# A change to a kernel

A Trainium2 kernel in raw Bass. Each change is traced through the code before it is run; then its result is given, and at the end why.

## The inputs

From the reference program:

~~~python
D_MODEL = 1024
BATCH = 1
SEQ = 256
DEPTH = 1
ATTN_HEADS = 8
ATTN_KV_HEADS = 2
ATTN_GROUP = ATTN_HEADS // ATTN_KV_HEADS
ATTN_HEAD_DIM = 64
ATTN_WIDTH = ATTN_HEADS * ATTN_HEAD_DIM
KV_WIDTH = ATTN_KV_HEADS * ATTN_HEAD_DIM
WINDOW = 128
ATTN_BLOCK = 128
HGRN_HEADS = 4
HGRN_DK = 128
HGRN_DV = 128
HGRN_WIDTH = HGRN_HEADS * HGRN_DK
HGRN_V_WIDTH = HGRN_HEADS * HGRN_DV
HGRN_CHUNK = 32
N_BRANCHES = 2
IN_WIDTH = ATTN_WIDTH + 2 * KV_WIDTH + 2 * HGRN_WIDTH + 2 * HGRN_V_WIDTH + N_BRANCHES * D_MODEL
PEER_HEADS = 8
PEER_N_KEYS = 128
PEER_N_EXPERTS = PEER_N_KEYS * PEER_N_KEYS
PEER_KEY_DIM = 128
PEER_TOPK = 16
PEER_TOKEN_BLOCK = 128
EPS = 1e-6
MASK_VALUE = -1e30
N_MEM = 256
D_MIX = D_MODEL
D_A = D_MIX // 4
D_B = D_MIX // 4
D_C = D_MIX // 2
H_A = 4
H_B = 4
H_C = 4
DH_A = D_A // H_A
DH_B = D_B // H_B
DH_C = D_C // H_C
CHUNK = 128
CONV_B = 31
CONV_C = 4
CONV_F = 3
N_XHEADS = 4
DH_X = D_MODEL // N_XHEADS
D_FF = ((8 * D_MODEL // 3 + 255) // 256) * 256
def setup_inputs(seed=0):
    out = dict(first_inputs(seed))
    for name, value in second_inputs(seed + 1).items():
        if name != "x":
            out[name + "_2"] = value
    return out
def setup_inputs(seed=0):
    import zlib
    import numpy as np
    out = dict(_drawn_inputs(seed))
    spreads = {}
    factors = {'hgrn_lb_logits': 3.351,
     'norm_mix_g_2': 2.989,
     'b_igate_2': 64.0,
     'ln_a_g_2': 8.0,
     'ln_a_b_2': 8.0,
     'conv_b_b_2': 4.061,
     'gn_b_g_2': 8.0,
     'gn_b_b_2': 8.0,
     'conv_c_b_2': 3.574,
     'hn_c_g_2': 7.824,
     'skip_c_2': 8.0,
     'norm_x_g_2': 8.0,
     'norm_mem_g_2': 8.0,
     'norm_ffn_g_2': 11.962,
     'conv_f_b_2': 17.227,
     'final_g_2': 7.844}
    for name, (base, spread) in spreads.items():
        noise = np.random.default_rng([zlib.crc32(name.encode()), seed]).standard_normal(out[name].shape)
        drawn = base * np.exp(spread * noise) if base else spread * noise
        out[name] = __import__('jax').numpy.asarray(drawn.astype(out[name].dtype))
    for name, factor in factors.items():
        out[name] = (out[name] * factor).astype(out[name].dtype)
    return out
~~~

## The kernel

This version passes the check below. Parts that the changes do not touch are left out, as marked.

~~~python
from contextlib import ExitStack
import numpy as np
import concourse.bass as bass
from concourse import mybir
ALU = mybir.AluOpType
ACT = mybir.ActivationFunctionType
F32 = mybir.dt.float32
F32R = mybir.dt.float32r
BF16 = mybir.dt.bfloat16
F16 = mybir.dt.float16
U32 = mybir.dt.uint32
I32 = mybir.dt.int32
AX = mybir.AxisListType.X
P = 128
D = 1024
# ... lines 16 to 23 left out
NRAW = 4
NSPL = 3
OB = 8
OP = OB // 2
GATE_UP = 2.0 ** 15
NG = 32
NJ = P // NG
# ... lines 31 to 40 stand in the diff
    ("w_in_hi", 4),
    ("w_in_g", 16),
    ("w_ap", 4),
    ("w_hp", 4),
    ("w_out", 8),
    ("w_pq", 16),
    ("u", 128),
# ... lines 48 to 61 left out
KEEP = [
    ("ident", 128), ("g_mix", 8), ("g_ffn", 8), ("g_mix2", 8), ("g_x2", 8), ("g_mem2", 8), ("g_ffn2", 8),
    ("iota", 128), ("iota16", 16),
    ("cfw", 66), ("cfb", 22), ("pick", NG),
# ... lines 66 to 84 left out
BASE, NU = {}, 0
for _name, _k in STREAMS:
    BASE[_name] = NU
# ... lines 88 to 98 left out
        first[name] = len(last)
        for u in range(a, b, size):
            n[by] += 1
            last.append(BASE[name] + u + size - 1)
            freed.append((by, n[by]))
    return last, freed, first
PAIR_LAST, PAIR_FREED, PAIR = pair_table()
# ... lines 106 to 112 stand in the diff
    return BASE["w2_t"] + 6 <= slot < BASE["w2_t"] + 14
def low_table():
    out, n = [], {"lo_dve": 0, "lo_pool": 0}
    for i in range(NU):
        by = "lo_pool" if on_pool(i) else "lo_dve"
        n[by] += 1
        out.append((by, n[by]))
# ... lines 120 to 129 left out
U1_STEPS = (1,) * 13 + (2,)
SEMS = """
hi lo_dve lo_pool w acc0 acc1 acc2 ev_act ev_dve
n_sq n_sum n_rstd n_scaled n_scaled0 n_tr n_hi n_lo r_add r_part final half
sig lb_dve lb_act at_bias at_pe at_act at_dve hi_ev hg_pe hg_act hg_dve mg_sum mg_hi mg_lo
sc_pe sc_act rt_pe rt_act rt_dve g_og g_pe g_mul ca_hi ca_lo
wsT wg_hi wg_lo gr_pe gr_act gr_dve ma_pe ma_act ma_dve ma_pool mb_pe mb_act mb_dve mc_pe mc_act mc_dve
# ... lines 137 to 143 stand in the diff
        self.sem, self.n = sem, 0
    def __call__(self, ins):
        self.n += 1
        return ins.then_inc(self.sem, 1)
class Side:
    def __init__(self):
        self.lists, self.marks = [[], [], [], []], set()
# ... lines 151 to 166 left out
def build(nc, x, mem, wdram, keep_d, con0_d, con1_d, con2_d, keys_d, w2c_d, gf_d, gf2_d,
          gffn_d, utab, out):
    ctx = ExitStack()
    with ctx:
        def sb(name, n, dt=F32, c=ctx):
            return c.enter_context(nc.sbuf_tensor(name, [P, n], dt))
        def sem(name):
            return ctx.enter_context(nc.semaphore(name))
# ... lines 175 to 179 left out
        xres = sb("xres", 2048)
        hTh = sb("hTh", 2048, F32R)
        hTl = sb("hTl", 2048, F32R)
        small = sb("small", 256)
# ... lines 184 to 198 left out
            R1 = (sb("R1h", 4096, F32R, c), sb("R1l", 4096, F32R, c))
        with ExitStack() as c:
            A2 = sb("A2", 32768, c=c)
        with ExitStack() as c:
            R3 = (sb("R3h", 4096, F32R, c), sb("R3l", 4096, F32R, c))
            A3 = sb("A3", 24576, c=c)
        A4 = sb("A4", 8192)
# ... lines 206 to 212 stand in the diff
                             "s_mem", "s_out", "s_w0", "s_rest"))
        def pick(tile, at, table):
            def f(name, a=0, b=None):
                o, n = table[name]
                return tile[:, at + o + a:at + o + (n if b is None else b)]
            return f
        def t3(ap, a):
# ... lines 220 to 228 left out
        def a2(at, n):
            return A2[:, at:at + n]
# ... lines 231 to 234 left out
        K_ = pick(keep, 0, KOFF)
# ... lines 236 to 265 left out
        lbv = small[:, 16:20]
        omlb = small[:, 20:24]
        lbs = small[:, 24:48]
        ats = small[:, 64:96]
        decay = small[:, 128:160]
        mhalf = small[:, 250:251]
# ... lines 272 to 285 left out
        qT = t3(a2(11776, 4096), 16)
        sc_store = [a2(15872, 2048), a2(17920, 2048)]
        scw = a2(19968, 2048)
        cand = a2(22016, 2048)
        candw = a2(24064, 2048)
        oh2 = a2(28160, 2048)
        keys = a2(26112, 2048)
        val = a2(30208, 256)
        idx = a2(30464, 256)
        idxf = a2(30720, 256)
        best = a2(30976, 128)
        posu = a2(31104, 384)
        posf = a2(31488, 256)
        bex = scw[:, 256:384]
        sel_i = [scw[:, 0:128], scw[:, 128:256]]
        acts = t3(A2[:, 0:P * TD], P)
        hrep = a2(31744, 1024)
# ... lines 303 to 314 stand in the diff
            return t3((hTh, hTl)[part][:, :], 8)[:, n % 8, :]
        memx = a3(0, 2048)
        mscr = a3(2048, 2048)
        yT = two(sub(R3, 0, 2048), 8)
        mT = two(sub(R3, 2048, 4096), 8)
        assert 8192 + at0 + 2048 <= TD * 70 and 8192 + at0 + 4096 <= TD * 79
        C2 = pick(A3, 0, OFF2)
# ... lines 322 to 350 left out
        cols20 = small[:, 64:84]
        Rc, emc, wic = cols20[:, 0:8], cols20[:, 8:16], cols20[:, 16:20]
        hst = small[:, 84:132]
        hmv = t3(small[:, 132:148], 8)
        dn, hq, hs, hb = (small[:, o:o + 8] for o in (148, 156, 164, 208))
        stg = small[:, 176:208]
# ... lines 357 to 364 left out
        sx = small[:, 200:248]
# ... lines 366 to 375 left out
        def pe_program(e):
# ... lines 377 to 956 left out
            lin_T(BASE["u"], 62, hTv, KD, steps=U1_STEPS, c0=NG)
            side.drain()
            lin_T(BASE["u"] + 62, G_DENSE - 62, hTv, KD, c0=NG)
            side.lists[0] += [gates(0), gates(1)]
            lin_T(BASE["u"] + G_DENSE, P - G_DENSE, hTv, KD, c0=NG)
            for i in range(4):
                use(i)
            for n in range(128):
# ... lines 965 to 972 left out
                if m == 127:
                    e.wait_ge(s["pk_used"], 2 * NPK)
                    for h in range(2):
                        mm(banks[h][0:NG, :], K_("pick"), pk_acc[:, h * 512:(h + 1) * 512], False, False)
# ... lines 977 to 1055 left out
        def act_program(e):
# ... lines 1057 to 1059 left out
            def act(o, i, func, **kw):
                return e.activation(o, i, func, **kw)
            def hi(i):
# ... lines 1063 to 1067 left out
                act(W(i)[0], raw[i % NRAW][:, :], ACT.Copy).then_inc(s["hi"], 1)
            def squares(src, scratch, b, h):
                o = b * D + h * 512
                act(scratch[:, o:o + 512], src[:, o:o + 512], ACT.Square, scale=float(D ** -0.5),
                    accum_out=small[:, 4 * b + h:4 * b + h + 1]).then_inc(s["n_sq"], 1)
            def residual_squares(r, scratch, blocks=range(TB)):
                for b in blocks:
                    for h in range(2):
                        e.wait_ge(s["r_add"], 4 * r + 2 * b + h + 1)
                        squares(xres, scratch, b, h)
            def part_squares(r, scratch):
                for b, h, n in ((0, 0, 512), (0, 1, 512), (1, 0, 512), (1, 1, 256)):
# ... lines 1080 to 1084 left out
                    act(scratch[:, o:o + n], xres[:, o:o + n], ACT.Square, scale=float(D ** -0.5),
                        accum_out=small[:, 4 * b + h:4 * b + h + 1]).then_inc(s["n_sq"], 1)
            def scaled0(r, dst, n=4):
                e.wait_ge(s["n_rstd"], 2 * r + 1)
                for c in range(n):
                    act(dst[:, c * 256:c * 256 + 256], xres[:, c * 256:c * 256 + 256], ACT.Copy, scale=small[:, 2:3]
                        ).then_inc(s["n_scaled0"], 1)
            def norm_hi_tiles(j, gname, tiles=range(KD)):
                for k in tiles:
                    e.wait_ge(s["n_tr"], 8 * j + k + 1)
                    o = k // 4 * 256
                    act(hTv[0][:, k, :], banks[k % 4][:, o:o + 256], ACT.Copy, scale=K_(gname, k, k + 1)
                        ).then_inc(s["n_hi"], 1)
            def norm_hi(j, gname, dst, k2, bks=(0, 1, 2, 3)):
                e.wait_ge(s["n_tr"], 8 * j + 4 + k2 + 1)
                for kk in range(2):
                    k = 2 * k2 + kk
                    act(dst[0][:, k, :], banks[bks[k2]][:, kk * 256:(kk + 1) * 256], ACT.Copy,
                        scale=K_(gname, k, k + 1)).then_inc(s["n_hi"], 1)
# ... lines 1104 to 1123 left out
            def attention(blk):
# ... lines 1125 to 1130 left out
                for h in range((4, 3)[blk]):
                    act(Ev[:, h, :], Sv[:, h, :], ACT.Exp, bias=mx[:, h:h + 1], accum_out=sm_[:, h:h + 1])
                yield
                if blk:
                    for h in range(3, 6):
                        act(Ev[:, h, :], Sv[:, h, :], ACT.Exp, bias=mx[:, h:h + 1], accum_out=sm_[:, h:h + 1])
                    yield
                for h in range((4, 6)[blk], 8):
                    ins = act(Ev[:, h, :], Sv[:, h, :], ACT.Exp, bias=mx[:, h:h + 1], accum_out=sm_[:, h:h + 1])
# ... lines 1140 to 1144 left out
                for kv in range(2):
                    for a in range(blk + 1):
                        g = kv * (blk + 1) + a
                        e.wait_ge(s["at_pe"], p0 + 4 + g + 1)
                        act(pTv[kv][:, a, :, :], t3(banks[g][:, :], 4), ACT.Copy).then_inc(s["at_act"], 1)
                    yield
                e.wait_ge(s["at_pe"], p0 + 4 + 2 * (blk + 1) + 1)
                act(yaT[0][:, :, blk * P:(blk + 1) * P], t3(banks[(2, 0)[blk]][:, :], 4), ACT.Copy
                    ).then_inc(s["at_act"], 1)
                yield
            def hgrn():
# ... lines 1156 to 1164 left out
                act(h_kinv, h_b, ACT.Exp, scale=-1.0).then_inc(s["hg_act"], 1)
# ... lines 1166 to 1171 left out
                for b in range(TB):
                    e.wait_ge(s["hg_pe"], b + 3)
                    act(kdT[:, b], t3(banks[b][:, :], 4), ACT.Copy).then_inc(s["hg_act"], 1)
# ... lines 1175 to 1186 left out
                e.wait_ge(own.sem, own.n)
                act(h_b, h_b, ACT.Exp, scale=-0.5).then_inc(s["hg_act"], 1)
# ... lines 1189 to 1191 left out
                act(yhT[0].rearrange("p a b -> p (a b)"), yo, ACT.Copy).then_inc(s["hg_act"], 1)
# ... lines 1193 to 1216 left out
            def cut_acts(n):
# ... lines 1218 to 1222 left out
                act(cut(0, n)[:, NG:T], acts[:, n, :], ACT.Copy).then_inc(s["ca_hi"], 1)
# ... lines 1224 to 1236 left out
            def bridge():
# ... lines 1238 to 1240 left out
                for b in range(TB):
                    for h in range(2):
                        e.wait_ge(s["final"], 2 * b + h + 1)
                        squares(xres, scr3, b, h)
# ... lines 1245 to 1248 left out
            def gate_rows():
# ... lines 1250 to 1253 left out
                e.wait_ge(own.sem, own.n)
# ... lines 1255 to 1259 left out
                act(emm, mm_, ACT.Exp, scale=-1.0).then_inc(s["gr_act"], 1)
# ... lines 1261 to 1263 left out
            def mixer_a():
# ... lines 1265 to 1267 left out
                act(yT[0][:, 0:2, :], t3(vg, 2), ACT.Copy).then_inc(s["ma_act"], 1)
                side.marks.add("y_a")
                yield
            def mixer_b():
# ... lines 1272 to 1282 left out
                e.wait_ge(own.sem, own.n)
                act(conv_p, conv_p, ACT.Exp, scale=-0.5).then_inc(s["mb_act"], 1)
# ... lines 1285 to 1288 left out
                for j in range(2):
                    own(act(conv_o[:, j * T:(j + 1) * T], conv_o[:, j * T:(j + 1) * T], ACT.Silu,
                            bias=C2("gnb", j, j + 1), scale=C2("gng", j, j + 1)))
                e.wait_ge(own.sem, own.n)
                act(yT[0][:, 2:4, :], t3(conv_o, 2), ACT.Copy).then_inc(s["mb_act"], 1)
                side.marks.add("y_b")
                yield
            def mixer_c():
# ... lines 1297 to 1306 left out
                for q, dst in enumerate([qTm, kTm]):
                    for j in range(2):
                        e.wait_ge(s["mc_pe"], 2 * q + j + 1)
                        act(dst[:, 2 * j:2 * j + 2, :], t3(banks[2 * q + j][:, :], 2), ACT.Copy,
                            scale=float(np.float32(P ** -0.5)) if q == 0 else 1.0).then_inc(s["mc_act"], 1)
                    yield
                for b in range(TB):
                    e.wait_ge(s["mc_pe"], 5 + b)
                    act(vn1[:, b, :, 0:P], t3(banks[b][:, :], 4), ACT.Copy).then_inc(s["mc_act"], 1)
                e.wait_ge(s["mc_pe"], 7)
                act(knm, t3(banks[2][:, :], 4), ACT.Copy).then_inc(s["mc_act"], 1)
                for h in range(4):
                    act(xcv[:, h, :], xcv[:, h, :], ACT.Copy, scale=C2("skip", h, h + 1)).then_inc(s["mc_act"], 1)
                yield
                e.wait_ge(s["gr_dve"], 5)
                for h in range(4):
                    e.wait_ge(*((s["hd_pe"], 3), (s["hd_mask"], 1))[h // 2])
                    for c in range(2):
                        o = (h % 2) * 256 + c * P
                        ins = act(Em[:, h, c, :], banks[2 + h // 2][:, o:o + P], ACT.Exp, scale=-1.0,
# ... lines 1327 to 1329 left out
                for h in range(4):
                    e.wait_ge(s["hd_act"], h + 1)
                    act(ksc[:, h, :], knm[:, h, :], ACT.Copy, scale=Em[:, h, 0, P - 1:P]).then_inc(s["hd_act"], 1)
                yield
                for j in range(2):
                    e.wait_ge(s["hd_pe"], 4 + j)
                    act(cn[:, 2 * j:2 * j + 2, :], t3(banks[2 + j][:, 0:258], 2), ACT.Copy).then_inc(s["hd_act"], 1)
                yield
                for h in range(4):
                    e.wait_ge(s["hd_pe"], 6 + h)
                    act(comb[:, h, :], banks[h][:, 258:387], ACT.Copy, scale=wic[:, h:h + 1]).then_inc(s["hd_act"], 1)
# ... lines 1341 to 1344 left out
                for h in range(4):
                    act(hn[:, h, 0, :], banks[h][:, 0:P], ACT.Identity, scale=hs[:, h:h + 1], bias=hb[:, h:h + 1]
# ... lines 1347 to 1349 left out
                for j in range(2):
                    e.wait_ge(s["hd_dve"], 13 + j)
                    act(yT[0][:, 4 + 2 * j:6 + 2 * j, :], xcT[:, 2 * j:2 * j + 2, :], ACT.Copy).then_inc(s["hd_act"], 1)
# ... lines 1353 to 1355 left out
            def cross():
                for h2 in range(2):
                    while pair[0] - PAIR["w_xq"] < 2 * (h2 + 1):
                        yield
                    for b in range(TB):
# ... lines 1361 to 1363 left out
                        for q in range(2):
                            ins = act(p2[:, g, q, :], t3(banks[b][:, :], 2)[:, q, :], ACT.Exp, bias=nm[:, q:q + 1],
                                      scale=1.0 / 16.0, accum_out=sm_[:, q:q + 1])
                        ins.then_inc(s["cr_act"], 1)
                        yield
                    for b in range(TB):
                        e.wait_ge(s["cr_pe"], 6 * h2 + 3 + b)
                        act(pT2[:, :, 2 * h2:2 * h2 + 2, b * P:(b + 1) * P], t4(banks[2 + b][:, :], 2, 2), ACT.Copy
                            ).then_inc(s["cr_act"], 1)
                    yield
                    for i in range(2):
                        h = 2 * h2 + i
                        e.wait_ge(s["cr_pe"], 6 * h2 + 5 + i)
                        act(oT2[0][:, 2 * h:2 * h + 2, :], t3(banks[i][:, :], 2), ACT.Copy).then_inc(s["cr_act"], 1)
                        side.marks.add(f"o{h}")
                    yield
            def copy_to(dst, n0=0):
                return lambda n, pb: act(dst[:, n0 + n:n0 + n + 2, :], pb, ACT.Copy).then_inc(s["ev_act"], 1)
            for b, landed in enumerate([s_in, s_in2]):
                e.wait_ge(landed, 16)
                squares(xres, scr, b, 0)
            scaled0(0, scr, 2)
            e.wait_ge(s_w0, 16)
            act(W(0)[0][:, 0:512], raw[0][:, 0:512], ACT.Copy).then_inc(s["hi_half"], 1)
            e.wait_ge(s_raw[0], 16)
            act(W(0)[0][:, 512:UNIT], raw[0][:, 512:UNIT], ACT.Copy).then_inc(s["hi"], 1)
# ... lines 1390 to 1392 left out
            act(W(1)[0][:, 0:512], raw[1][:, 0:512], ACT.Copy).then_inc(s["hi_half"], 1)
            norm_hi_tiles(0, "g_mix", range(3, 6))
            act(W(1)[0][:, 512:UNIT], raw[1][:, 512:UNIT], ACT.Copy).then_inc(s["hi"], 1)
# ... lines 1396 to 1402 left out
            act(aqT[:, 4, :], banks[6][:, 0:256], ACT.Copy)
            act(av, banks[6][:, 256:512], ACT.Copy).then_inc(s["ev_act"], 1)
            pair[0] += 1
            def take_in(n, pb):
                dst, func = [(q_s, ACT.Silu), (f_s, ACT.Sigmoid), (hg_s, ACT.Copy)][n // 4]
# ... lines 1408 to 1413 left out
            for b in range(TB):
                e.wait_ge(s["w"], BASE["w_in_hi"] + 4)
                act(hi_s[:, b * 512:(b + 1) * 512], banks[5 + b][:, :], ACT.Copy).then_inc(s["hi_ev"], 1)
            def take_gate(n, pb):
                act(ga[:, n:n + 2, :] if n < 8 else gh[:, n - 8:n - 6, :], pb, ACT.Copy).then_inc(s["ev_act"], 1)
# ... lines 1419 to 1423 left out
            def merge_hi(n, pb=None):
                if n:
                    e.wait_ge(s["mg_sum"], n // 2)
                    act(mrg[0][:, n - 2:n, :], ga[:, n - 2:n, :], ACT.Copy).then_inc(s["mg_hi"], 1)
# ... lines 1428 to 1435 left out
            norm_hi_tiles(1, "g_ffn")
            lin_T(BASE["w_pq"], 16, copy_to(qT))
            for b in range(TB):
                for g in range(4):
                    e.wait_ge(s["sc_pe"], 4 * b + g + 1)
                    act(sc_store[b][:, g * 512:(g + 1) * 512], banks[g][:, :], ACT.Copy).then_inc(s["sc_act"], 1)
            def gelu(n0):
# ... lines 1443 to 1450 stand in the diff
            lin_T(BASE["u"], 62, gelu(0), steps=U1_STEPS)
            side.drain()
            def first_cuts(u):
# ... lines 1454 to 1464 stand in the diff
                if n == 126:
                    continue
                side.step()
                if n == MEM_AT:
                    side.lists[0].append(mem_norm())
            side.lists[0].append(bridge())
            hi(BASE["w_xk"] + 2)
# ... lines 1472 to 1481 left out
            act(wgp[0][:, :], C2("wgate"), ACT.Copy).then_inc(s["wg_hi"], 1)
            def take2(n0):
                def f(n, pb):
                    n += n0
                    dst, func = ((aT, ACT.Copy) if n < 2 else (gT, ACT.Sigmoid) if n < 4 else
                                 (xcT[:, n - 4:n - 2, :], ACT.Copy) if n < 8 else
                                 (ocT[:, n - 8:n - 6, :], ACT.Sigmoid) if n < 12 else (uT, ACT.Gelu))
# ... lines 1489 to 1500 left out
            act(vg, banks[4 + pair[0] % 3][:, :], ACT.Gelu).then_inc(s["ev_act"], 1)
# ... lines 1502 to 1505 left out
            for i in range(2):
                lin_A(BASE["w_xv"] + 4 * i, 4, pair=False)
                for b in range(TB):
                    e.wait_ge(s["w"], BASE["w_xv"] + 4 * i + 4)
                    act(v2[:, b * D + i * 512:b * D + i * 512 + 512], banks[((4, 5), (6, 7))[i][b]][:, :], ACT.Copy
# ... lines 1511 to 1529 left out
            def ffn_copy(n, pb):
# ... lines 1531 to 1534 left out
                act(gF[:, z:z + T], pb[:, 0, :], ACT.Copy).then_inc(s["ff_a"], 1)
            def ffn_rest(u):
                if u % 2 == 0 and 2 <= u < 46:
# ... lines 1538 to 1540 left out
                    act(gF[:, z:z + T], cF[:, z:z + T], ACT.Gelu, bias=K_("cfb", j, j + 1)).then_inc(s["ff_g"], 1)
                elif u % 2 and 3 <= u < 47:
# ... lines 1543 to 1545 left out
                    act(aF[0][:, j, :], cF[:, z:z + T], ACT.Copy).then_inc(s["ff_h"], 1)
# ... lines 1547 to 1552 left out
            for i in range(3):
# ... lines 1554 to 1561 left out
                act(z, z, ACT.Copy, scale=small[:, 4 * (i // 2) + 2:4 * (i // 2) + 3]).then_inc(s["f_act"], 1)
            e.wait_ge(s["f_act"], 3)
            e.dma_start(out[P:2 * P, 0:512], xg[:, D:D + 512]).then_inc(s_out, 16)
        def dve_program(e):
# ... lines 1566 to 1568 left out
            def again():
                e.wait_ge(own.sem, own.n)
            def ts(o, i, s1, s2, op0, op1=ALU.bypass):
                if s2 is None:
                    return e.tensor_scalar(o, i, s1, None, op0)
                return e.tensor_scalar(o, i, s1, s2, op0, op1)
            def tt(o, a, b, op):
                return e.tensor_tensor(o, a, b, op)
            def stt(o, a, z, b, op0, op1, **kw):
                return e.scalar_tensor_tensor(o, a, z, b, op0, op1, **kw)
# ... lines 1579 to 1583 left out
            def rms_sum(r, b):
                st = small[:, 4 * b:4 * b + 4]
                e.wait_ge(s["n_sq"], 4 * r + 2 * b if r else b + 1)
                ts(st[:, 3:4], st[:, 0:1], st[:, 1:2], EPS, ALU.add, ALU.add).then_inc(s["n_sum"], 1)
            def scaled(r, src, dst, b, part=range(4)):
                e.wait_ge(s["n_rstd"], 2 * r + b + 1)
                for c in part:
                    o = b * D + c * 256
                    ts(dst[:, o:o + 256], src[:, o:o + 256], small[:, 4 * b + 2:4 * b + 3], None, ALU.mult
# ... lines 1593 to 1596 left out
            def norm_lo(j, gname, dst, k2, bks=(0, 1, 2, 3)):
                e.wait_ge(s["n_hi"], 8 * j + 2 * k2 + 2)
                for kk in range(2):
                    k = 2 * k2 + kk
                    stt(dst[1][:, k, :], banks[bks[k2]][:, kk * 256:(kk + 1) * 256], K_(gname, k, k + 1),
                        dst[0][:, k, :].bitcast(F32), ALU.mult, ALU.subtract).then_inc(s["n_lo"], 1)
            def add(stage, b0, last, b, h):
                e.wait_ge(*((s["acc0"], ACC0[stage]), (s["acc1"], ACC1[stage]), (s["w"], last))[b * (h + 1)])
                o = b * D + h * 512
                tt(xres[:, o:o + 512], banks[b0 + 2 * b + h][:, :], xres[:, o:o + 512], ALU.add).then_inc(s["r_add"], 1)
# ... lines 1607 to 1612 left out
            def part_add_and_sum(stage, b0, last, r, scratch):
# ... lines 1614 to 1616 left out
                if r == 7:
                    e.wait_ge(s_gf2, 16)
                    for h in range(2):
                        c = slice(512 * h, 512 * h + 512)
                        e.wait_ge(s["r_add"], 4 * at + h + 1)
                        tt(xg[:, c], xres[:, c], gfin2[:, c], ALU.mult).then_inc(s["f_xg"], 1)
                add(stage, b0, last, 1, 0)
                rms_sum(r, 0)
                z = xres[:, D + 512:2 * D]
                e.wait_ge(s["acc2"], ACC2[stage])
                tt(z, banks[b0 + 3][:, :], z, ALU.add).then_inc(s["r_part"], 1)
                z = xres[:, D + 768:2 * D]
# ... lines 1629 to 1632 left out
                own(stt(scratch[:, D + 768:2 * D], z, 1.0 / D, z, ALU.mult, ALU.mult, accum_out=small[:, 8:9]))
                again()
                st = small[:, 4:8]
                e.wait_ge(s["n_sq"], 4 * r + 2)
                own(ts(small[:, 9:10], st[:, 0:1], st[:, 1:2], EPS, ALU.add, ALU.add))
                again()
                tt(st[:, 3:4], small[:, 8:9], small[:, 9:10], ALU.add).then_inc(s["n_sum"], 1)
            def part_norm(stage, b0, last, r, dst):
                part_add_and_sum(stage, b0, last, r, dst)
                scaled(r, xres, dst, 1)
            def norm_lo_tiles(j, gname, tiles=range(KD)):
                for k in tiles:
                    e.wait_ge(s["n_hi"], 8 * j + k + 1)
                    o = k // 4 * 256
                    stt(hTv[1][:, k, :], banks[k % 4][:, o:o + 256], K_(gname, k, k + 1), hTv[0][:, k, :].bitcast(F32),
                        ALU.mult, ALU.subtract).then_inc(s["n_lo"], 1)
            def residual_norm(stage, b0, last, r, dst):
                add_and_sum(stage, b0, last, r)
                scaled(r, xres, dst, 0)
                rms_sum(r, 1)
                scaled(r, xres, dst, 1)
            def final_scale(r, g, b):
                e.wait_ge(s["n_rstd"], 2 * r + b + 1)
                for h in range(2):
                    z = xres[:, b * D + h * 512:b * D + (h + 1) * 512]
                    stt(z, z, small[:, 4 * b + 2:4 * b + 3], g[:, h * 512:(h + 1) * 512], ALU.mult, ALU.mult
# ... lines 1659 to 1680 left out
            def conv(dst, src, w, taps):
                own(ts(dst, src, w(taps - 1), None, ALU.mult))
                for j in range(taps - 1):
                    z = taps - 1 - j
                    again()
                    ins = stt(dst[:, z:T], src[:, 0:T - z], w(j), dst[:, z:T], ALU.mult, ALU.add)
# ... lines 1687 to 1689 left out
            def attention(blk):
# ... lines 1691 to 1694 left out
                for h2 in range(4):
                    e.wait_ge(s["at_pe"], p0 + h2 + 1)
                    stt(Sv[:, 2 * h2:2 * h2 + 2, :], t3(banks[h2][:, :], 2)[:, :, 0:nk], 0.125,
# ... lines 1698 to 1706 left out
                ts(mx, mx, -1.0, None, ALU.mult).then_inc(s["at_dve"], 1)
# ... lines 1708 to 1725 left out
            def hgrn():
# ... lines 1727 to 1729 left out
                for h in range(4):
                    if h == 2:
                        yield
                    ts(f4[:, h, :], f4[:, h, :], omlb[:, h:h + 1], lbv[:, h:h + 1], ALU.mult, ALU.add
# ... lines 1734 to 1737 left out
                own(ts(f_s, f_s, -1.0, 1.0, ALU.mult, ALU.add))
# ... lines 1739 to 1771 left out
                for n in range(7):
# ... lines 1773 to 1776 left out
                    for h in range(4):
                        if n == 0:
                            ins = e.tensor_copy(hSv[:, h, 1, :], pb[:, h * P:(h + 1) * P])
                        else:
                            ins = stt(hSv[:, h, n + 1, :], hSv[:, h, n, :], decay[:, h * 8 + n:h * 8 + n + 1],
# ... lines 1782 to 1792 left out
                for z in range(2):
                    e.wait_ge(s["hg_pe"], 14 + z)
                    ts(h_b[:, z * 512:(z + 1) * 512], banks[1 + z][:, :], EPS, None, ALU.add).then_inc(s["hg_dve"], 1)
# ... lines 1796 to 1802 left out
                stt(yo, yo, C1("g_hgrn"), h_b, ALU.mult, ALU.mult).then_inc(s["hg_dve"], 1)
# ... lines 1804 to 1838 left out
            def routing(b):
# ... lines 1840 to 1859 left out
                ts(posu[:, 128:256].bitcast(U32), pall, 4, None, ALU.logical_shift_right)
                own(ts(posu[:, 256:384].bitcast(U32), pall, 15, None, ALU.bitwise_and))
# ... lines 1862 to 1897 left out
                own(ts(gt, gt, GATE_UP, None, ALU.mult))
# ... lines 1899 to 1902 left out
                if b == 0:
                    for j in range(NJ):
                        q, z = slice(NG * j, NG * j + NG), slice(NPK * j, NPK * j + NPK)
                        own(stt(pk_f[q, :], sel_i[1][0:NG, z], float(P), sel_i[0][0:NG, z], ALU.mult, ALU.add))
                        own(e.tensor_copy(pk_gate[q, :], bex[0:NG, z]))
                    again()
                    e.tensor_copy(pk_idx, pk_f).then_inc(s["pk_idx"], 1)
                yield
            def rep_h(j):
                q = slice(NG * j, NG * j + NG)
                if j == 0:
# ... lines 1914 to 1945 stand in the diff
                o1, o2 = t4(oh1[:, :], OP, P), og[:, :].rearrange("p (m j i r) -> p m j i r", m=OP, j=2, r=2)
                eq, io = t4(og_eq[:, :], OP, 64), t3(iota_b[:, :], P)
                gv = gate2[:, :].rearrange("p (m j r) -> p m j r", j=2, r=2)
                def build(g):
                    G, t = NGRP * half + g, NG + g * OB
                    if G:
                        e.wait_ge(s["g_pe"], G)
# ... lines 1953 to 1964 left out
                def weigh(g):
# ... lines 1966 to 1969 left out
                    stt(sl, banks[gate_bank(half, g)][:, :].rearrange("p (t i) -> p i t", t=OB), 1.0 / GATE_UP, sl,
# ... lines 1971 to 1978 left out
            def cut_acts(n):
# ... lines 1980 to 1982 left out
                if n == 2:
                    for z in (hTh, hTl):
                        own(e.memset(t3(z[:, :].bitcast(F32), 8)[:, :, 0:NG], 0.0))
                    again()
                tt(cut(1, n)[:, NG:T], acts[:, n, :], cut(0, n)[:, NG:T].bitcast(F32), ALU.subtract
# ... lines 1988 to 2001 left out
            def bridge():
# ... lines 2003 to 2011 left out
                scaled(4, xres, scr3, 0)
                yield
                scaled(4, xres, scr3, 1)
# ... lines 2015 to 2018 left out
            def gate_rows():
                yield
                e.wait_ge(s["gr_pe"], 1)
                own(ts(li, banks[0][0:4, 0:256], C2("bi")[0:4, :], None, ALU.add))
                ts(t0, banks[0][32:36, 0:256], C2("bf")[0:4, :], None, ALU.add).then_inc(s["gr_dve"], 1)
                e.wait_ge(s["gr_dve"], 1)
                own(ts(lf, t0, 0.0, None, ALU.min))
                own(ts(t1, t0, 0.0, None, ALU.max))
# ... lines 2027 to 2051 left out
                ts(t0[:, P:T], pm[:, P:T], -1.0, mm_[:, P - 1:P], ALU.mult, ALU.add).then_inc(s["gr_dve"], 1)
# ... lines 2053 to 2058 left out
            def mixer_a():
# ... lines 2060 to 2066 left out
                for z, o in zs:
                    again()
                    ts(o[:, 8:9], o[:, 7:8], LN_EPS, None, ALU.add).then_inc(s["ma_dve"], 1)
                yield
                for b, (z, o) in enumerate(zs):
                    e.wait_ge(s["ma_pool"], b + 1)
                    own(ts(z, z, o[:, 6:7], o[:, 9:10], ALU.subtract, ALU.mult))
# ... lines 2074 to 2094 left out
            def mixer_b():
# ... lines 2096 to 2104 left out
                for n in B_TAPS:
                    for z in range(z + 1, z + n + 1):
                        i = (30 - z) % 31
                        z %= 31
                        for j in range(2):
                            w = C2("cbw", 31 * j + i, 31 * j + i + 1)
                            e.wait_ge(own.sem, tap[j])
                            if z == 1:
                                ins = ts(acc[:, j, 1:T], aT[:, j, 0:T - 1], w, C2("cbb", j, j + 1), ALU.mult, ALU.add)
                            else:
                                ins = stt((out_ if z == 0 else acc)[:, j, z:T], aT[:, j, 0:T - z], w, acc[:, j, z:T],
# ... lines 2116 to 2127 left out
                ts(conv_p, banks[7][:, :], LN_EPS, None, ALU.add).then_inc(s["mb_dve"], 1)
# ... lines 2129 to 2139 left out
            def mixer_c():
                yield
                for j2 in range(2):
# ... lines 2143 to 2148 left out
                    for i in range(3, -1, -1):
                        z = 3 - i
                        for q in range(2):
                            j = 2 * j2 + q
                            o, w = banks[2 + j2][:, q * T:(q + 1) * T], C2("ccw", 4 * j + i, 4 * j + i + 1)
                            if z == 0:
                                ins = ts(o, xcT[:, j, :], w, None, ALU.mult)
                            else:
                                e.wait_ge(own.sem, tap[q])
                                ins = stt(o[:, z:T], xcT[:, j, 0:T - z], w, o[:, z:T], ALU.mult, ALU.add)
# ... lines 2159 to 2184 left out
                own(stt(hq, dn, -1.0, dn, ALU.mult, ALU.max))
# ... lines 2186 to 2196 left out
                ts(hq, hq, LN_EPS, None, ALU.add).then_inc(s["hd_dve"], 1)
# ... lines 2198 to 2201 left out
                stt(hb, hmv[:, :, 0], -1.0, hs, ALU.mult, ALU.mult).then_inc(s["hd_dve"], 1)
                e.wait_ge(s["hd_dve"], 8)
                for h in range(4):
                    ts(hn[:, h, 1, :], comb[:, h, 0:P], hs[:, 4 + h:5 + h], hb[:, 4 + h:5 + h], ALU.mult, ALU.add
# ... lines 2206 to 2210 left out
                for j in range(2):
                    e.wait_ge(s["hd_pe"], 10 + j)
                    for h in (2 * j, 2 * j + 1):
                        own(stt(xcT[:, h, :], banks[2 + j][:, (h % 2) * T:(h % 2 + 1) * T], C2("hng", h, h + 1),
# ... lines 2215 to 2227 left out
            def cross():
                for h2 in range(2):
                    while pair[0] - PAIR["w_xq"] < 2 * (h2 + 1):
                        yield
                    for b in range(TB):
# ... lines 2233 to 2237 left out
                        ts(nm, mx, -1.0 / 16.0, None, ALU.mult).then_inc(s["cr_dve"], 1)
# ... lines 2239 to 2252 left out
            for b, landed in enumerate([s_in, s_in2]):
                e.wait_ge(landed, 16)
                o = b * D + 512
                stt(scr[:, o:o + 512], xres[:, o:o + 512], 1.0 / D, xres[:, o:o + 512], ALU.mult, ALU.mult,
                    accum_out=small[:, 4 * b + 1:4 * b + 2]).then_inc(s["x_sq"], 1)
                e.wait_ge(s["x_sq"], b + 1)
                rms_sum(0, b)
            scaled(0, xres, scr, 0, (2, 3))
            scaled(0, xres, scr, 1)
# ... lines 2262 to 2282 left out
            own(ts(omlb, lbv, -1.0, 1.0, ALU.mult, ALU.add))
# ... lines 2284 to 2326 left out
            for z in first_cut:
                own(e.memset(t3(z[:, :].bitcast(F32), 2)[:, :, 0:NG], 0.0))
# ... lines 2329 to 2351 left out
            ts(t3(maskb, 4), C2("causal").unsqueeze(1).to_broadcast([P, 4, P]), NEG, -NEG, ALU.mult, ALU.add
# ... lines 2353 to 2412 left out
            z = xres[:, D + 512:2 * D]
            stt(z, z, small[:, 6:7], gfin2[:, 512:D], ALU.mult, ALU.mult).then_inc(s["final"], 1)
        def pool_program(e):
# ... lines 2416 to 2420 left out
                    h, l = W(i)
                    e.tensor_tensor(l, raw[i % NRAW][:, :], h.bitcast(F32), ALU.subtract).then_inc(s["lo_pool"], 1)
            def rstd(r, blocks=range(TB)):
                for b in blocks:
                    st = small[:, 4 * b:4 * b + 4]
                    e.wait_ge(s["n_sum"], 2 * r + b + 1)
                    e.tensor_tensor(st[:, 2:3], st[:, 3:4], mhalf, ALU.pow).then_inc(s["n_rstd"], 1)
# ... lines 2428 to 2447 stand in the diff
                e.tensor_tensor(hq, hq, mhalf.to_broadcast([P, 8]), ALU.pow).then_inc(s["hd_pool"], 1)
                yield
            def mixer_a():
                for b in range(TB):
                    o = stg[:, 16 * b:16 * b + 16]
                    e.wait_ge(s["ma_dve"], b + 1)
                    e.tensor_tensor(o[:, 9:10], o[:, 8:9], mhalf, ALU.pow).then_inc(s["ma_pool"], 1)
# ... lines 2455 to 2463 left out
            e.wait_ge(own.sem, own.n)
# ... lines 2465 to 2480 left out
                e.tensor_tensor(bias8[:, h * 256:(h + 1) * 256], bias8[:, h * 256:(h + 1) * 256], C0("wmask"), ALU.add
                                ).then_inc(s["at_bias"], 1)
            rstd(1)
            e.wait_ge(s["n_scaled"], 10)
            lo(BASE["w_pq"] + 1)
            units(BASE["u"], 128)
            for n in range(128):
# ... lines 2488 to 2496 stand in the diff
            lo(BASE["w_xk"] + 2)
            rstd(3)
            rstd(4)
            e.wait_ge(s_con2, 16)
            for h in range(4):
                e.tensor_tensor(wsT[:, h * P:(h + 1) * P], wsT[:, h * P:(h + 1) * P], C2("causal"), ALU.mult
                                ).then_inc(s["wsT"], 1)
# ... lines 2504 to 2518 left out
            e.tensor_tensor(xg[:, D:D + 512], xres[:, D:D + 512], gfin2[:, 0:512], ALU.mult).then_inc(s["f_xd"], 1)
            rstd(7, (1,))
        def sp_program(e):
# ... lines 2522 to 2536 left out
            e.dma_start(xres[:, 0:D], x[0:P, :]).then_inc(s_in, 16)
            e.dma_start(xres[:, D:2 * D], x[P:2 * P, :]).then_inc(s_in2, 16)
# ... lines 2539 to 2550 left out
            e.dma_start(hrep, gffn_d.partition_broadcast(P)).then_inc(s_gffn, 16)
# ... lines 2552 to 2570 left out
            e.dma_start(out[P:2 * P, 512:D], xres[:, D + 512:2 * D]).then_inc(s_out, 16)
# ... lines 2572 to 2594 left out
def shape_constants():
# ... lines 2596 to 2601 left out
    return {
# ... lines 2603 to 2608 left out
        "pick": i[:, None] % NG == np.arange(NG)[None, :],
# ... lines 2610 to 2703 left out
~~~

## The check

Each version is built for the chip and then run in the instruction-level simulator with its race detector on. The run must end, and the outputs must be finite and agree with the reference within bounds. A version can fail by a data race, a semaphore race, a deadlock, NaN or inf, wrong values, a read of memory that it has not written, or a refusal by the build. The simulator fills memory that was never written with NaN and refuses most reads of bytes that still belong to an earlier tile.

## Change 1, to the kernel above

~~~diff
--- before.py
+++ after.py
@@ -31,10 +31,10 @@
 NPK = P // NJ
 TD = T - NG
 NGRP = TD // OB
-EARLY = 12
+NBUF = 3
 G_DENSE = 70
-REP_AT, GATHER_AT, DOT_AT = 38, 44, 48
-GATHER_V, ACC_V = 56, 60
+REP_AT, GATHER_AT, MUL_AT, SUM_AT = 50, 60, 64, 65
+GATHER_V, ACC_V = 40, 44
 MEM_AT = 81
 STREAMS = [
     ("w_in_t", 18),
@@ -106,7 +106,7 @@
 def on_pool(i):
     slot = i - 2
     z = slot - BASE["u"]
-    if 0 <= z < GATHER_AT or (GATHER_AT <= z < 62 or 72 <= z < DOT_AT + 2 * NPK) and z % 2:
+    if 0 <= z < 62:
         return True
     if slot == BASE["w_xk"] or i in (BASE["w_pq"] + 1, BASE["w_up"] + 1):
         return True
@@ -137,7 +137,7 @@
 hd_pe hd_act hd_dve hd_pool mask xv_ev cr_pe cr_act cr_dve
 ff_a ff_c ff_g ff_h ff_lo
 own_act own_dve own_pool zeros x_sq hi_half lo_half lo_first f_xg f_xd f_act hd_mask
-pk_idx pk_used pk_act
+pk_idx pk_rep pk_mul pk_used pk_act pk_co
 """.split()
 class Own:
     def __init__(self, sem):
@@ -206,7 +206,7 @@
         R4 = (sb("R4h", 5632, F32R), sb("R4l", 5632, F32R))
         s = {n: sem(f"s_{n}") for n in SEMS}
         s_raw = [sem(f"s_raw{i}") for i in range(NRAW)]
-        s_pick = [sem(f"s_pick{i}") for i in range(6)]
+        s_pick = [sem(f"s_pick{i}") for i in range(NBUF)]
         s_gffn = sem("s_gffn")
         s_in, s_in2, s_keep, s_con0, s_con1, s_con2, s_keys, s_w2c, s_gf, s_gf2, s_mem, s_out, s_w0, s_rest = (
             sem(n) for n in ("s_in", "s_in2", "s_keep", "s_con0", "s_con1", "s_con2", "s_keys", "s_w2c", "s_gf", "s_gf2",
@@ -303,12 +303,10 @@
         pk_acc = hrep
         pk_idx = small[:, 16:16 + NPK].bitcast(U32)
         pk_gate, pk_dot, pk_co, pk_f = (small[:, o:o + NPK] for o in (48, 80, 112, 144))
-        def pk_slot(g):
-            return g % 3 if g < EARLY else 3 + g % 3
         def pk_buf(g):
-            return a2((26112, 27136, 16896, 28672, 29696, 30720)[pk_slot(g)], 1024)
+            return a2(28672 + 1024 * (g % NBUF), 1024)
         def pk_landed(g):
-            return s_pick[pk_slot(g)], 16 * ((g if g < EARLY else g - EARLY) // 3 + 1)
+            return s_pick[g % NBUF], 16 * (g // NBUF + 1)
         def cut(part, n):
             if n < 2:
                 return t3(first_cut[part][:, :], 2)[:, n, :]
@@ -1443,8 +1441,6 @@
                 def f(n, pb):
                     if TD * (n0 + n + 2) > 15872:
                         e.wait_ge(s["rt_dve"], 8)
-                    if TD * (n0 + n + 2) > 16896:
-                        e.wait_ge(s["pk_used"], EARLY)
                     act(acts[:, n0 + n:n0 + n + 2, :], pb[:, :, 0:TD], ACT.Gelu).then_inc(s["ev_act"], 1)
                 return f
             side.lists[0] += [routing(0), routing(1)]
@@ -1454,11 +1450,20 @@
                 if u == 64:
                     cut_acts(0)
                     cut_acts(1)
+                pick_sum(u + 62)
+            def pick_sum(u):
+                g, r = divmod(u - SUM_AT, 2)
+                if r == 0 and 0 <= g < NPK:
+                    e.wait_ge(s["pk_mul"], g + 1)
+                    z = pk_buf(g)
+                    act(z, z, ACT.Copy, accum_out=pk_dot[:, g:g + 1]).then_inc(s["pk_used"], 1)
+                if g == NPK and r == 0:
+                    e.wait_ge(s["pk_used"], NPK)
+                    act(pk_co, pk_dot, ACT.Gelu).then_inc(s["pk_act"], 1)
             lin_T(BASE["u"] + 62, 66, gelu(62), first_cuts)
-            e.wait_ge(s["pk_used"], NPK)
-            act(pk_co, pk_dot, ACT.Gelu).then_inc(s["pk_act"], 1)
             for n in range(128):
                 hi(BASE["v"] + n + 2)
+                pick_sum(P + n)
                 if n == 62:
                     side.drain()
                 cut_acts(n + 2)
@@ -1914,32 +1919,14 @@
                     e.wait_ge(s_gffn, 16)
                     e.wait_ge(s["r_add"], 4)
                     e.wait_ge(s["n_rstd"], 3)
-                own(stt(hrep[q, :], xres[0:NG, 0:D], small[0:NG, 2:3], hrep[q, :], ALU.mult, ALU.mult))
+                stt(hrep[q, :], xres[0:NG, 0:D], small[0:NG, 2:3], hrep[q, :], ALU.mult, ALU.mult).then_inc(s["pk_rep"], 1)
             def pick_u(u):
                 if REP_AT <= u < REP_AT + 2 * NJ and (u - REP_AT) % 2 == 0:
                     rep_h((u - REP_AT) // 2)
-                g, r = divmod(u - DOT_AT, 2)
-                if r == 0 and 0 <= g < NPK:
-                    if g == 0:
-                        again()
-                    e.wait_ge(*pk_landed(g))
-                    z = pk_buf(g)
-                    stt(z, z, 1.0, hrep, ALU.mult, ALU.mult, accum_out=pk_dot[:, g:g + 1]).then_inc(s["pk_used"], 1)
             def pick_v(n):
-                if n == ACC_V - 2:
+                if n == ACC_V - 4:
                     e.wait_ge(s["pk_act"], 1)
-                    own(tt(pk_co, pk_co, pk_gate, ALU.mult))
-                i, r = divmod(n - ACC_V, 2)
-                if r == 0 and 0 <= i < NPK:
-                    e.wait_ge(*pk_landed(NPK + i))
-                    again()
-                    z, c = pk_buf(NPK + i), pk_co[:, i:i + 1]
-                    if i == 0:
-                        ins = ts(pk_acc, z, c, None, ALU.mult)
-                    else:
-                        e.wait_ge(s["pk_used"], NPK + i)
-                        ins = stt(pk_acc, z, c, pk_acc, ALU.mult, ALU.add)
-                    ins.then_inc(s["pk_used"], 1)
+                    tt(pk_co, pk_co, pk_gate, ALU.mult).then_inc(s["pk_co"], 1)
             def gates(half):
                 lo64 = 64 * half
                 e.wait_ge(s["rt_dve"], 8)
@@ -2428,20 +2415,43 @@
             def gather(g):
                 if g == 0:
                     e.wait_ge(s["pk_idx"], 1)
-                if g == EARLY:
                     e.wait_ge(s["rt_dve"], 8)
-                if g >= 3 and not EARLY <= g < EARLY + 3:
-                    e.wait_ge(s["pk_used"], g - 2)
+                if g >= NBUF:
+                    e.wait_ge(s["pk_used"], g - NBUF + 1)
                 table, i = (utab, g) if g < NPK else (vtab, g - NPK)
                 e.indirect_dma_start(out=pk_buf(g), out_offset=None, in_=table,
                                      in_offset=bass.IndirectOffsetOnAxis(ap=pk_idx[:, i:i + 1], axis=0)
-                                     ).then_inc(s_pick[pk_slot(g)], 16)
+                                     ).then_inc(s_pick[g % NBUF], 16)
+            def picks(u):
+                g, r = divmod(u - GATHER_AT, 2)
+                if r == 0 and 0 <= g < NPK:
+                    gather(g)
+                g, r = divmod(u - MUL_AT, 2)
+                if r == 0 and 0 <= g < NPK:
+                    if g == 0:
+                        e.wait_ge(s["pk_rep"], NJ)
+                    e.wait_ge(*pk_landed(g))
+                    z = pk_buf(g)
+                    e.tensor_tensor(z, z, hrep, ALU.mult).then_inc(s["pk_mul"], 1)
+            def picks_v(n):
+                i, r = divmod(n - GATHER_V, 2)
+                if r == 0 and 0 <= i < NPK:
+                    gather(NPK + i)
+                i, r = divmod(n - ACC_V, 2)
+                if r == 0 and 0 <= i < NPK:
+                    e.wait_ge(*pk_landed(NPK + i))
+                    z, c = pk_buf(NPK + i), pk_co[:, i:i + 1]
+                    if i == 0:
+                        e.wait_ge(s["pk_co"], 1)
+                        ins = e.tensor_scalar(pk_acc, z, c, None, ALU.mult)
+                    else:
+                        e.wait_ge(s["pk_used"], NPK + i)
+                        ins = e.scalar_tensor_tensor(pk_acc, z, c, pk_acc, ALU.mult, ALU.add)
+                    ins.then_inc(s["pk_used"], 1)
             def units(u0, n, steps=(1,)):
                 for i in range(u0, u0 + n):
                     lo(i + 2)
-                    g, r = divmod(i - BASE["u"] - GATHER_AT, 2)
-                    if r == 0 and 0 <= g < NPK:
-                        gather(g)
+                    picks(i - BASE["u"])
                     side.step(steps[(i + 1) % len(steps)])
             def mixer_c():
                 e.wait_ge(s["hd_dve"], 7)
@@ -2488,9 +2498,8 @@
                 lo(BASE["v"] + n + 2)
                 if n == 126:
                     continue
-                i, r = divmod(n - GATHER_V, 2)
-                if r == 0 and 0 <= i < NPK:
-                    gather(NPK + i)
+                picks(P + n)
+                picks_v(n)
                 side.step()
                 if n == MEM_AT:
                     side.lists[0].append(mem_norm())
~~~

### Trace

1. The diff, hunk by hunk.
 - Constants: `EARLY` goes, `NBUF = 3` comes, and the schedule positions move.
 - `on_pool`: Pool owns slots 0..61 of `u`, with no odd slots later.
 - `SEMS`: adds `pk_rep`, `pk_mul`, `pk_co`. `s_pick` shrinks from 6 to 3.
 - `pk_buf`: three 1024-column buffers at A2 28672.
 - ACT: `gelu` loses its `pk_used` wait. `pick_sum` does the sum, and the gelu of `pk_dot` moves to v trip 1.
 - DVE: `rep_h` increments `pk_rep`. The dot products and accumulation leave, and one product with `pk_gate` stays.
 - Pool: `gather` waits change. `picks` multiplies, `picks_v` accumulates; both loops call `picks`, and the v loop also calls `picks_v`.

2. Sizes. NPK = 128/4 = 32 and TD = 256-32 = 224. `acts` covers A2 0..128*224 = 28672. `pk_buf` covers 28672..31744 and `hrep` covers 31744..32768. Do the buffers meet `acts` or `hrep`? They touch at the ends and do not overlap. The dropped `EARLY` wait in `gelu` guarded old buffers at 16896, 26112 and 27136, and those no longer exist. Semaphores: three named ones are added and three `s_pick` are removed, so the count is unchanged.

3. The buffers lie over `oh2` (28160..30208), `val`, `idx`, `idxf`, `best`, `posu` and `posf` (ending at 31744), all routing scratch. The first write is gather(0), which has `e.wait_ge(s["pk_idx"], 1)` and now also `e.wait_ge(s["rt_dve"], 8)`. The same value guards `gates` and the `acts` columns that overwrite `scw`, so it marks both routing blocks finished. Its increments are in left-out lines. On the printed lines, all three buffers are first written after it, because gathers 1 and 2 follow gather(0) on Pool.

4. Can that wait, now at u = 60, stop the pipeline? Routing on PE, ACT and DVE may finish only in `side.drain()` after `lin_T(BASE["u"], 62, ...)`. PE therefore needs low parts of tiles 0..61 before its drain. `units` calls `lo(i + 2)` first, and `on_pool` uses `slot = i - 2`, so u = 60 produces tile 62 before gather(0) blocks. Tiles 0..61 come from u <= 59 or earlier. PE can reach its drain, and the raw slots for tiles 62 and 63 reuse those of tiles 58 and 59, already read. No cycle closes.

5. Lows afterwards. From slot 62 `on_pool` is false for `u`, so DVE makes tile 64 onward. `low_table` is built from the same predicate, so the counts agree. Pool still owns slot 61, made after the gather, and it is needed only after the drain. That closes it.

6. `hrep`. `rep_h` runs on DVE at u = 50, 52, 54, 56 and each `stt` does `then_inc(s["pk_rep"], 1)`, giving 4. Pool waits `e.wait_ge(s["pk_rep"], NJ)` with NJ = 4 before its first product. The removed `again()` covered only DVE's own read of `hrep` in the dots, and DVE no longer reads it after `rep_h`. The operands start in different quadrants for j > 0, which the Trainium skill's VectorE page warns can hang with an exposed later instruction. The operands are unaltered, but the dots' earlier position after them is gone. The removed `again()` came after all four anyway, so its removal does not increase exposure between the four. The other DVE instructions there are in left-out lines.

7. The u phase by hand.
 - gather 0, 1, 2 go at u = 60, 62, 64 without a buffer wait. mul(0) goes at 64, after `s_pick[0] >= 16`, and raises `pk_mul` to 1.
 - ACT at u = 65 waits `pk_mul >= 1`, sums buffer 0 in place, and raises `pk_used` to 1.
 - Pool at u = 66 does gather(3) into buffer 0 after `pk_used >= 1`, then mul(1).
 - Middle, g = 16: gather at 92 waits `pk_used >= 14`, so sum 13 in buffer 1 is over. 16 % 3 = 1. mul at 96 waits `s_pick[1] >= 16*6 = 96`, and gathers 1, 4, 7, 10, 13, 16 are six.
 - Last, g = 31: gather at 122, mul at 126, sum at 127.
 Each wait names work placed earlier in the other engine's order, so no cycle forms.

8. Does ACT reach position 127? `first_cuts(u)` uses local u, and `pick_sum(u + 62)` over 66 units covers 62..127. At 127, divmod(62, 2) gives g = 31, r = 0. In v, n = 0 gives g = 31, r = 1, which does nothing. n = 1 gives g = 32, r = 0, and ACT waits `pk_used >= 32`, its own sums, then writes `pk_co`. The body of `lin_T` is left out, so one callback per unit is taken from the `u == 64` test.

9. `pk_dot` and legality on ACT. Each column is written once through `accum_out`, which `squares` uses too. Copy is an activation, and the Trainium skill's activation page says the accumulator output works the same whichever table is read. Source and destination are SBUF, and in place.

10. `pk_co`. ACT writes it and raises `pk_act`. DVE at n = ACC_V - 4 = 40 waits `pk_act >= 1`, multiplies in place, and raises `pk_co`. `pk_gate` was written on DVE, and `again()` after those copies settled it. Pool waits `pk_co >= 1` at i = 0.

11. The v phase by hand.
 - gather(32) at n = 40 goes into buffer 2 after `pk_used >= 30`, which covers g = 29. 33 and 34 wait 31 and 32.
 - n = 44: acc(0) waits `s_pick[2] >= 16*11 = 176`. Gathers 2, 5, ..., 32 are eleven. It raises `pk_used` to 33.
 - n = 46: gather(35) waits 33, which acc(0) supplied earlier on the same queue. acc(1) then waits 33.
 - Last: gather(63) at n = 102 waits 61, and acc(31) at 106 waits 63 and raises 64.
 n = 126 is skipped and no pick stands there. `picks(P + n)` gives g >= 34 for gathers and >= 32 for products, so nothing repeats.

12. Is `pk_used` met by two engines' increments at once? ACT gives 1..32 in order. Pool's 33rd follows `pk_co`, which follows `pk_act`, which follows ACT's wait for 32. The two ranges are ordered. PE's wait for `2 * NPK` = 64 still means the last accumulation.

13. `pk_acc = hrep`: Pool's first write comes after reads by all 32 products. Those raised `pk_mul`, ACT consumed them, and the chain of step 12 reaches Pool. The running sum waits `pk_used >= NPK + i`, which is the explicit wait that the Trainium skill's GPSIMD page requires between dependent Pool instructions. Each `s_pick[k]` has one DMA in flight, since its next gather follows consumption.

14. Engine legality. Pool gets `tensor_tensor` mult, `tensor_scalar` and `scalar_tensor_tensor`, all with SBUF fp32 operands and a `[P, 1]` scalar. No PSUM is touched. The Trainium skill does not say that `scalar_tensor_tensor` is accepted on GpSimd, so this is a residual risk of a build refusal, with no printed line against it.

15. Later users of `small` and A2. Picks end at n = 106, and `mem_norm` starts at 81 using A3 5250..9346, that is A2 13442..17538, away from the buffers. Gathers end at 102, and the accumulations used to end at 122, so releases only move earlier.

16. Weighing. No fault was found. The riskiest access is gather(0) over routing scratch, closed by `e.wait_ge(s["rt_dve"], 8)`. Its blocking is harmless because `lo(i + 2)` stands before it. The forecast is a pass, with Pool's `scalar_tensor_tensor` the main remaining doubt.

Verdict before the run: it passes the check (chance of passing: 81 in 100).

### Result

The version was refused by the build.

~~~text
ValueError: I-17986: Engine Pool is invalid for TensorScalarPtr instruction. Must be DVE. A scalar_tensor_tensor runs only on the Vector engine (DVE), and the compiler refuses the program. Use nc.vector.scalar_tensor_tensor
  line 2595, in build: @block.gpsimd
  line 2597, in _: pool_program(e)
  line 2502, in pool_program: picks_v(n)
  line 2449, in picks_v: ins = e.scalar_tensor_tensor(pk_acc, z, c, pk_acc, ALU.mult, ALU.add)
~~~

## Trying a fix

Step 14 left this open as a risk of refusal. At line 2449 `picks_v` calls `e.scalar_tensor_tensor` on Pool, which the message allows only on DVE. A repair must keep the accumulation on Pool, splitting it into product and sum, with the sum waiting for the product.

~~~diff
--- before.py
+++ after.py
@@ -2447,5 +2447,7 @@
                     else:
                         e.wait_ge(s["pk_used"], NPK + i)
-                        ins = e.scalar_tensor_tensor(pk_acc, z, c, pk_acc, ALU.mult, ALU.add)
+                        e.tensor_scalar(z, z, c, None, ALU.mult).then_inc(s["pk_mul"], 1)
+                        e.wait_ge(s["pk_mul"], NPK + i)
+                        ins = e.tensor_tensor(pk_acc, z, pk_acc, ALU.add)
                     ins.then_inc(s["pk_used"], 1)
             def units(u0, n, steps=(1,)):
~~~

The build had already gone past the i = 0 `tensor_scalar` on Pool, and `tensor_tensor` is used there throughout. The scaled buffer raises `pk_mul` from 32 to 32 + i, so the sum's wait is exact; `pk_used` still rises once per pick, after the buffer's last read. ACT's 32 waits on `pk_mul` are over through `pk_co`. The remaining risk is a later refusal or a fault in the rest of the change that the refusal hid. Chance of passing: 80 in 100.

The patched version passed the check.

The run confirms that the split cures the refusal and that nothing behind it fails the check; the patched version was not run on a chip. The accumulation stays on Pool, at the price of the fused operation: 31 trips now take a product, a wait and a sum. Keeping it there is the aim of the change and not a demand of the build, whose message offers `nc.vector.scalar_tensor_tensor` instead. Whether the `pk_mul` wait between the two is needed was not tested alone. No other printed Pool line needs the mend.

## Why change 1 failed

The deciding rule is one of engine legality and comes from the message: the fused operation exists on the Vector engine alone, whatever its operands are. Before the change it stood in `pick_v` as `stt(pk_acc, z, c, pk_acc, ALU.mult, ALU.add)` inside `dve_program`, so the engine in `e` was the right one.

On a chip. The build refuses this version, so no program exists and nothing reaches a chip.

The trace in hindsight. Step 14 named the right operation but did not settle it. It checked memory, dtype and scalar shape, left the engine as "a residual risk", and step 16 forecast a pass. That the operation may move between engines was assumed. The printed code gave a warning but no proof: every printed `scalar_tensor_tensor` of the passing kernel goes through `stt` in `dve_program`, while the printed Pool compute lines there use `e.tensor_tensor`.

Step 13 orders the first write of `pk_acc` correctly, by the chain of step 12 through `pk_used >= NPK` and `pk_co`. It overstates the Trainium skill's GPSIMD page, which asks for a wait where a Pool instruction reads partitions that a different core wrote; the running sum is read on the partitions where it was written. The counts in steps 7, 8 and 11 agree with the printed code on recount; that of step 8 takes one callback per unit from `lin_T`, whose body is left out.

To carry over. When a change moves an instruction to another engine, check that engine's right to that very instruction before its operands; a `scalar_tensor_tensor` is refused on Pool, since it runs only on the Vector engine.
